# A change to a kernel

A Trainium2 kernel in raw Bass. Each change is traced through the code before it is run; then its result is given, and at the end why.

## The inputs

From the reference program:

~~~python
D_MODEL = 2048
BATCH = 1
SEQ = 256
DEPTH = 1
DEC_BATCH = 8
DEC_SEQ = 8
PAST_LEN = 256
PAGE_SIZE = 128
HEAD_DIM = 128
NSA_HEADS = 8
NSA_KV_HEADS = 2
NSA_GROUP = NSA_HEADS // NSA_KV_HEADS
CMP_LEN = 32
CMP_STRIDE = 16
SEL_BLOCK = 64
SEL_TOP_N = 16
WINDOW = 512
FORCE_BONUS = 1.0e4
MOBA_HEADS = 4
MOBA_BLOCK = 256
MOBA_TOP_K = 3
MEM_HEADS = 4
N_MEM = 256
NSA_Q_BLOCK = 64
MOBA_Q_BLOCK = 32
NSA_WIDTH = NSA_HEADS * HEAD_DIM
NSA_KV_WIDTH = NSA_KV_HEADS * HEAD_DIM
MOBA_WIDTH = MOBA_HEADS * HEAD_DIM
MEM_WIDTH = MEM_HEADS * HEAD_DIM
N_BRANCH = 3
IN_SPLITS = (NSA_WIDTH, 2 * NSA_KV_WIDTH, 2 * NSA_KV_WIDTH, 2 * NSA_KV_WIDTH, 3 * NSA_HEADS, NSA_WIDTH,
             MOBA_WIDTH, 2 * MOBA_WIDTH, MOBA_WIDTH, MEM_WIDTH, MEM_WIDTH, N_BRANCH * D_MODEL)
IN_WIDTH = sum(IN_SPLITS)
RMS_EPS = 1e-6
NEG_INF = -1e30
kernel_name = 'hybrid_nsa_moba_memory_step'
_drawn_inputs = setup_inputs
def setup_inputs(seed: int = 0) -> dict:
    key = jax.random.key(seed)
    ks = jax.random.split(key, 24)
    f32 = jnp.float32
    n_pages = PAST_LEN // PAGE_SIZE
    n_pool = (5 * DEC_BATCH * n_pages + 3) // 4
    win_rows = min(WINDOW, PAST_LEN)
    def nrm(k, shape, scale):
        return jax.random.normal(k, shape, f32) * scale
    page_table = jax.random.permutation(ks[0], n_pool)[:DEC_BATCH * n_pages].reshape(DEC_BATCH, n_pages).astype(jnp.int32)
    return {
        'x_prompt': nrm(ks[1], (BATCH, SEQ, D_MODEL), 1.0),
        'x_sample': nrm(ks[2], (DEC_BATCH, DEC_SEQ, D_MODEL), 1.0),
        'cache_cmp_kv': nrm(ks[3], (DEPTH, n_pool, PAGE_SIZE, 2, NSA_KV_HEADS, HEAD_DIM), 1.0),
        'cache_sel_kv': nrm(ks[4], (DEPTH, n_pool, PAGE_SIZE, 2, NSA_KV_HEADS, HEAD_DIM), 1.0),
        'cache_moba_kv': nrm(ks[5], (DEPTH, n_pool, PAGE_SIZE, 2, MOBA_HEADS, HEAD_DIM), 1.0),
        'cache_win_kv': nrm(ks[6], (DEPTH, DEC_BATCH, win_rows, 2, NSA_KV_HEADS, HEAD_DIM), 1.0),
        'cache_mem_kv': nrm(ks[7], (DEPTH, DEC_BATCH, N_MEM, 2, MEM_HEADS, HEAD_DIM), 1.0),
        'page_table': page_table,
        'mem_prompt': nrm(ks[8], (BATCH, N_MEM, D_MODEL), 1.0),
        'norm_g': 1.0 + nrm(ks[9], (DEPTH, D_MODEL), 0.1),
        'w_in': nrm(ks[10], (DEPTH, D_MODEL, IN_WIDTH), D_MODEL ** -0.5),
        'phi_pos': nrm(ks[11], (DEPTH, 2, CMP_LEN, HEAD_DIM), 0.1),
        'phi_w1': nrm(ks[12], (DEPTH, 2, CMP_LEN, HEAD_DIM, HEAD_DIM), (CMP_LEN * HEAD_DIM) ** -0.5),
        'phi_w2': nrm(ks[13], (DEPTH, 2, HEAD_DIM, HEAD_DIM), HEAD_DIM ** -0.5),
        'mem_norm_g': 1.0 + nrm(ks[14], (DEPTH, D_MODEL), 0.1),
        'w_mem_kv': nrm(ks[15], (DEPTH, D_MODEL, 2 * MEM_WIDTH), D_MODEL ** -0.5),
        'w_br_nsa': nrm(ks[16], (DEPTH, NSA_WIDTH, D_MODEL), NSA_WIDTH ** -0.5),
        'w_br_moba': nrm(ks[17], (DEPTH, MOBA_WIDTH, D_MODEL), MOBA_WIDTH ** -0.5),
        'w_br_mem': nrm(ks[18], (DEPTH, MEM_WIDTH, D_MODEL), MEM_WIDTH ** -0.5),
        'w_out': nrm(ks[19], (DEPTH, D_MODEL, D_MODEL), D_MODEL ** -0.5),
        'final_norm_g': 1.0 + nrm(ks[20], (D_MODEL,), 0.1),
    }
def setup_inputs(seed=0):
    import zlib
    import numpy as np
    out = dict(_drawn_inputs(seed))
    spreads = {}
    factors = {'phi_pos': 5.805}
    for name, (base, spread) in spreads.items():
        noise = np.random.default_rng([zlib.crc32(name.encode()), seed]).standard_normal(out[name].shape)
        drawn = base * np.exp(spread * noise) if base else spread * noise
        out[name] = jnp.asarray(drawn.astype(out[name].dtype))
    for name, factor in factors.items():
        out[name] = (out[name] * factor).astype(out[name].dtype)
    return out
~~~

## The kernel

This version passes the check below. Parts that the changes do not touch are left out, as marked.

~~~python
import numpy as np
import concourse.bass as bass
from concourse import mybir
from contextlib import ExitStack
P = 128
D_MODEL, SEQ, DEC_BATCH, DEC_SEQ, PAST, PAGE = 2048, 256, 8, 8, 256, 128
HD, NSA_H, GROUPS, MOBA_H, MEM_H, N_MEM = 128, 8, 2, 4, 4, 256
REP = NSA_H // GROUPS
CMP_LEN, CMP_STRIDE = 32, 16
N_CMP = SEQ // CMP_STRIDE - 1
EPS = 1e-6
NEG = -1e30
# ... lines 13 to 16 left out
PAGES = PAST // PAGE
KEYS_S = PAST + DEC_SEQ
SEQS = DEC_BATCH + 1
SCALE = HD ** -0.5
W_CMP, W_SEL, W_WIN, W_GN = 1024, 1536, 2048, 2560
W_ZN, W_QB, W_KB, W_ZB, W_QM, W_ZM, W_GM = 2584, 3608, 4120, 5144, 5656, 6168, 6680
NG = 3 * NSA_H
J_K, J_MEM, J_CMP, J_Q, J_PHI, J_V, J_Z, J_G0, J_MRG, J_OUT, J_END = 0, 4, 8, 10, 16, 20, 24, 32, 40, 64, 72
# ... lines 25 to 30 stand in the diff
f32r = mybir.dt.float32r
i32 = mybir.dt.int32
ALU = mybir.AluOpType
ACT = mybir.ActivationFunctionType
AX = mybir.AxisListType.X
class Chain:
    def __init__(self, eng, sem):
# ... lines 38 to 44 left out
    def add(self, ins):
        self.at += 1
        ins.then_inc(self.sem, 1)
# ... lines 48 to 50 left out
    def link(self, ins):
        self.wait(self.add(ins))
    def settle(self):
        self.n, self.at = self.n + self.at, 0
def build(nc, A):
    ctx = ExitStack()
    with ctx:
# ... lines 58 to 72 left out
        w_hi = fixed("w_hi", [P, 2, KB, P], f32r)
        w_lo = fixed("w_lo", [P, 2, KB, P], f32r)
# ... lines 75 to 81 left out
        mask_cmp = fixed("mask_cmp", [P, 2, CMP_STRIDE])
# ... lines 83 to 87 left out
        pages = fixed("pages", [1, DEC_BATCH * PAGES], i32)
        inv = fixed("inv", [P, TOK])
        st = fixed("st", [P, 16])
# ... lines 91 to 100 left out
        Z_, O_, Q_, K_, V_, G_ = F, F + 20480, F + 40960, F + 61440, F + 81920, F + 94208
# ... lines 102 to 109 left out
        cmp_t = at("cmp_t", [P, 2, 2 * SEQS + 1, SEQ], f32, Z_)
# ... lines 111 to 113 left out
        c_hi = at("c_hi", [P, CMP_STRIDE, (2 * SEQS + 1) * CMP_STRIDE], f32r, V_)
        c_lo = at("c_lo", [P, 2 * SEQS + 1, SEQ], f32r, Z_)
        c_lo_pos = at("c_lo_pos", [P, CMP_STRIDE, (2 * SEQS + 1) * CMP_STRIDE], f32r, Z_)
# ... lines 117 to 185 left out
        W, (S0, S1, S2, P0, P1, OB) = bank[:2], bank[2:]
        gate_dram = nc.dram_tensor("gate_scratch", [N_SMP, NG], f32, kind="Internal").ap()
        vc_dram = nc.dram_tensor("vc_scratch", [2 * DEC_BATCH * N_CMP, P], f32, kind="Internal").ap()
# ... lines 189 to 198 left out
        (gains_in, ones_rdy, second_hi, second_lo, next_hi, next_lo, x_squared, m_squared, x_summed, m_summed, ss_done, rms_v, rms_r, hi_x, lo_x, hi_m, lo_m, gn_in, gn_rdy, gn_done, gn_copied,
         consts_in, g_turned, g_tanh, g_rows, pages_in, cmp_in, cmp_in2, c_hi_rdy, c_lo_rdy, c_half, mem_back, pos_in, own_cmp, hid_x, hid_e, hid_rdy, kc_done,
         kc_rdy, im_v, im_r, im_rdy, v_turned, v_rows_rdy, kv_out, gate_wr, gate_rd, vnew_wr, win_wr) = [sem(n) for n in (
             "gains_in ones_rdy second_hi second_lo next_hi next_lo x_squared m_squared x_summed m_summed ss_done rms_v rms_r hi_x lo_x hi_m lo_m gn_in gn_rdy gn_done gn_copied "
             "consts_in g_turned g_tanh g_rows pages_in cmp_in cmp_in2 c_hi_rdy c_lo_rdy c_half mem_back pos_in own_cmp hid_x hid_e hid_rdy kc_done "
             "kc_rdy im_v im_r im_rdy v_turned v_rows_rdy kv_out gate_wr gate_rd vnew_wr win_wr").split()]
# ... lines 205 to 211 left out
        (oz_rdy, oz_hi_rdy, oz_lo_rdy, mrg_rdy, mrg_hi_rdy, mrg_lo_rdy, y_in, y_sums, y_half, y_put, y_pres, y_squared, y_ssd, y_v, y_r, y_turned, y_inv, y_gained, y_rdy, y_wr) = [
            sem(n) for n in ("oz_rdy oz_hi_rdy oz_lo_rdy mrg_rdy mrg_hi_rdy mrg_lo_rdy y_in y_sums y_half y_put y_pres y_squared y_ssd y_v y_r "
                             "y_turned y_inv y_gained y_rdy y_wr").split()]
        dve_chain = sem("dve_chain")
        carrier = sem("carrier")
        block = ctx.enter_context(nc.Block())
        def one(t, idx, n=TOK, first=0):
# ... lines 219 to 234 stand in the diff
                return p_x[:, q, :]
            return flat[:, P:3 * P] if q else flat[:, 0:P]
        pb_past = pb[:, 0:KEYS_S]
        pb_cmp = pb[0:64, 288:288 + N_CMP]
        pb_x = pb[:, 3 * P - DEC_SEQ:5 * P]
        def tokens(queue, n):
# ... lines 241 to 249 left out
        def _(sp):
# ... lines 251 to 261 left out
            def page_of(b, n):
                return sp.value_load(pages[0:1, b * PAGES + n:b * PAGES + n + 1], min_val=0, max_val=A["n_pool"] - 1)
            def compression_page(b, n):
                page = page_of(b, n)
                for c in range(2):
                    sp.dma_start(cmp_t[:, c, 2 * b:2 * b + 2, n * PAGE:(n + 1) * PAGE],
                                 A["cmp_pages"][bass.ds(page, 1), c, :, :, :].rearrange("a p g r -> p (a g) r")).then_inc(cmp_in if b < FIRST_SEQS else cmp_in2, 16)
# ... lines 269 to 321 left out
            def load_values(b):
# ... lines 323 to 330 left out
                for rows, cols in ((slice(0, DEC_SEQ), slice(0, 4 * P)), (slice(P - DEC_SEQ, P), slice(4 * P, 8 * P))):
                    sp.dma_start(vs_new[rows, cols], vnew_dram[b * DEC_SEQ:(b + 1) * DEC_SEQ, cols]).then_inc(vs_in, 16)
                sp.dma_start(vs_new[32:32 + N_CMP, 0:2 * P].rearrange("n (g e) -> n g e", g=GROUPS),
                             vc_dram[2 * b * N_CMP:2 * (b + 1) * N_CMP, :].rearrange("(g n) e -> n g e", g=GROUPS)).then_inc(vs_in, 16)
# ... lines 335 to 366 left out
        def _(pool):
# ... lines 368 to 374 left out
            for dst, name in ((w_phi2, "phi_w2"), (dist, "dist"), (mask_cmp, "mask_cmp"),
                              (vis_cmp, "vis_cmp"), (slopes, "slopes"), (ident, "ident")):
                pool.dma_start(dst[:], A[name]).then_inc(consts_in, 16)
# ... lines 378 to 380 left out
            src = gate_dram.rearrange("(b t) (h k) -> k h t b", t=DEC_SEQ, k=3)
            for k in range(3):
                for h in range(NSA_H):
                    if k == 0:
                        dst = gate_smpc[h * DEC_SEQ:(h + 1) * DEC_SEQ, :]
                    else:
                        r0 = (k - 1) * 64 + h * DEC_SEQ
                        dst = gate_smp[r0:r0 + DEC_SEQ, :]
                    with nc.allow_non_contiguous_dma(reason="few gates"):
                        pool.dma_start(dst, src[k, h]).then_inc(gate_rd, 16)
            for u in range(2):
                pool.wait_ge(mm_done[u], J_MEM + 5)
            pool.dma_start(cmp_t[:, :, 2 * SEQS, :], A["phi_pos"]).then_inc(pos_in, 16)
# ... lines 394 to 399 left out
            pool.wait_ge(v_rows_rdy, 2 + 4)
# ... lines 401 to 406 left out
            pool.wait_ge(v_rows_rdy, 12 + 2)
            pool.dma_start(vnew_dram, v_new[64:P].rearrange("p t d -> p (t d)")).then_inc(vnew_wr, 16)
            pool.wait_ge(vnew_wr, 16)
            for dst, name in ((bias_nsa, "bias_nsa"), (bias_x, "bias_x")):
                pool.dma_start(dst[:], A[name]).then_inc(bias_in, 16)
# ... lines 412 to 435 left out
            with pool.Fori(0, KB // 2 - 1) as k:
                for u in range(2):
# ... lines 438 to 440 left out
                    nc.gpsimd.tensor_tensor(y_ss[:], y_ss[:], y_sq[:, u, :], ALU.add).then_inc(y_sums, 1)
# ... lines 442 to 446 left out
        def _(act):
            def split_hi(u, j):
                act.wait_ge(raw_ready[u], j * 16 + 16)
                act.wait_ge(mm_done[u], j + 1)
                nc.scalar.activation(w_hi[:, u], raw[:, u], ACT.Copy).then_inc(hi_ready[u], 1)
            act.sem_inc(v_rows_rdy, 2)
# ... lines 453 to 467 left out
            def second_high(n):
                k0, k1 = HEAD[n]
                act.wait_ge(second_in[max(n, 1)], 16)
                nc.scalar.activation(w_hi[:, 1, k0:k1], raw[:, 1, k0:k1], ACT.Copy).then_inc(second_hi, 1)
            def next_high(n):
                act.wait_ge(next_in[n], 16)
                nc.scalar.activation(w_hi[:, 0, 4 * n:4 * n + 4], raw[:, 0, 4 * n:4 * n + 4], ACT.Copy).then_inc(next_hi, 1)
# ... lines 475 to 514 left out
            nc.scalar.activation(st[:, 10:12], st[:, 8:10], ACT.Sqrt).then_inc(im_r, 1)
# ... lines 516 to 519 left out
            def turned_v(u, n, idx, m, new):
                act.wait_ge(v_turned, n - 3)
                tb = (P0, P1)[u]
                nc.scalar.activation(v_new[64:P, bass.ds(new, 1), :].rearrange("p a c -> p (a c)"),
                                     tb[64:P, 256:384], ACT.Copy)
                nc.scalar.activation(v_rows[:, :, bass.ds(idx * P, P)],
                                     tb[:, 0:256].rearrange("p (n d) -> p n d", n=2), ACT.Copy).then_inc(v_rows_rdy, 1)
# ... lines 527 to 535 left out
                act.wait_ge(mm_done[n], J_MEM + 5)
            for n in range(2):
                nc.scalar.activation(mem_rows[:, n, :], (S2, OB)[n][:], ACT.Copy, scale=st[:, 10 + n:11 + n]).then_inc(v_rows_rdy, 2)
            act.wait_ge(v_rows_rdy, 2 + 4)
            for n in range(2):
                act.dma_start(A["memv_out"][n * P:(n + 1) * P], mem_rows[:, n, :]).then_inc(v_out[n], 16)
                act.sem_inc(v_out[n], 16)
# ... lines 543 to 559 stand in the diff
                act.wait_ge(hid_x, c + 1)
                nc.scalar.activation(he[:, c, 0:270], hx[:, c, 0:270], ACT.Tanh, scale=0.5).then_inc(hid_e, 1)
            split_hi(0, J_PHI + 1)
# ... lines 563 to 571 stand in the diff
            split_hi(0, J_V)
            hidden_tanh(1)
            act.wait_ge(mm_done[1], J_V + 1)
            for n in range(4):
                act.wait_ge(v_raw_in[n], 16)
                nc.scalar.activation(w_hi[:, 1, 4 * n:4 * n + 4], raw[:, 1, 4 * n:4 * n + 4], ACT.Copy).then_inc(v_hi_rdy, 1)
            act.sem_inc(hi_ready[1], 1)
            act.wait_ge(vcs_ready, 1)
            nc.scalar.activation(vc_rows[0:DEC_BATCH * N_CMP].rearrange("p n e -> p (n e)"), S0[0:DEC_BATCH * N_CMP, 0:2 * P], ACT.Copy).then_inc(vcs_copied, 1)
            act.wait_ge(vcs_copied, 1)
            for n in range(2):
                act.dma_start(vc_dram[n * DEC_BATCH * N_CMP:(n + 1) * DEC_BATCH * N_CMP, :], vc_rows[0:DEC_BATCH * N_CMP, n, :]).then_inc(vcs_wr, 16)
# ... lines 584 to 592 left out
            def prompt_exps(i):
                act.wait_ge(max_rdy, i * 4 + 1)
                for q in range(2):
                    softmax_rows(p_c[:, q, 0:N_CMP], q, nmx[:, q:q + 1])
# ... lines 597 to 605 left out
            def sample_exps(b):
                act.wait_ge(bmax_rdy, b * 2 + 1)
                nc.scalar.activation(pb_past, pb_past, ACT.Exp, bias=nmx[:, 0:1], accum_out=sums[:, 0:1]).then_inc(bexp_done, 1)
                nc.scalar.activation(pb_cmp, S0[0:64, 272:272 + N_CMP], ACT.Exp, bias=nmx[0:64, 1:2],
# ... lines 610 to 622 left out
            for i in range(NSA_H):
                act.wait_ge(pt_ready, i * 3 + 2)
                nc.scalar.activation(pt_ab[:, 1, :], P1[:], ACT.Copy).then_inc(pt_win_copied, 1)
                z_tanh_tile(0, i)
                act.wait_ge(o_ready, i + 1)
                nc.scalar.activation(o_t[:, i, 0:SEQ], OB[:, 0:SEQ], ACT.Copy)
                nc.scalar.activation(o_t[:, i + NSA_H, 0:SEQ], OB[:, SEQ:2 * SEQ], ACT.Copy).then_inc(o_copied, 1)
# ... lines 630 to 638 left out
            for b in range(DEC_BATCH):
# ... lines 640 to 643 left out
                nc.scalar.activation(o_win[:], OB[:, 64:P], ACT.Copy).then_inc(bo_copied, 1)
                nc.scalar.activation(o_t[:, NSA_H:HEADS, SEQ + b * DEC_SEQ:SEQ + (b + 1) * DEC_SEQ].rearrange("p (q h) t -> p q h t", q=2),
                                     OB[:, P:2 * P].rearrange("p (h q t) -> p q h t", q=4, t=DEC_SEQ)[:, 0:2], ACT.Copy).then_inc(bo_copied, 1)
                gate0_tile(1, b)
            def oz_high(h0, h1):
                for h in range(h0, h1):
                    act.wait_ge(oz_rdy, h + 1)
                    nc.scalar.activation(oz_hi[:, h, :], oz[:, h % 2, :], ACT.Copy).then_inc(oz_hi_rdy, 1)
            oz_high(0, 4)
            for k in range(KB // 2):
# ... lines 654 to 660 left out
                for u in range(2):
                    split_hi(u, k * 3 + (J_MRG + 3))
                    act.wait_ge(mrg_rdy, k * 2 + u + 1)
                    nc.scalar.activation(mrg_hi[:, k * 2 + u, :], bt[:, 0, :], ACT.Copy).then_inc(mrg_hi_rdy, 1)
# ... lines 665 to 668 left out
            def gained_half(u, h):
                kb = KB - 2 + u
                act.wait_ge(y_put, 2 * h + u + 1)
                nc.scalar.activation(y_out[:, h, kb, :], y_t[:, kb, h * HALF:(h + 1) * HALF], ACT.Copy, scale=gains[:, 2, kb:kb + 1]).then_inc(y_gained, 1)
# ... lines 673 to 683 left out
            for h in range(2):
# ... lines 685 to 688 left out
                nc.scalar.activation(st[:, 3:5], st[:, 0:2], ACT.Sqrt).then_inc(y_r, 1)
        @block.vector
        def _(dve):
            ch = Chain(dve, dve_chain)
            def split_lo(u, j):
                dve.wait_ge(hi_ready[u], j + 1)
                nc.vector.tensor_tensor(w_lo[:, u], raw[:, u], w_hi[:, u].bitcast(f32), ALU.subtract).then_inc(lo_ready[u], 1)
# ... lines 696 to 702 left out
            def root_input(n, total, v_sem):
                nc.vector.tensor_scalar(rt[:, 0, 0:n], total, 1.0 / D_MODEL, EPS, ALU.mult, ALU.add).then_inc(v_sem, 1)
            def inverse_root(n, out, r_sem, count):
                v, t, y = rt[:, 0, 0:n], rt[:, 1, 0:n], out[:, 0:n]
                dve.wait_ge(r_sem, count)
# ... lines 708 to 712 left out
            def low_part(lo, x, hi, gain, k0, k1, ready, done):
                for kb in range(k0, k1):
                    dve.wait_ge(ready, kb + 1)
                    nc.vector.scalar_tensor_tensor(lo[:, kb, :], x[:, kb, :], gains[:, gain, kb:kb + 1], hi[:, kb, :].bitcast(f32),
                                                   ALU.mult, ALU.subtract).then_inc(done, 1)
            def key_tile(n, bk, j):
                dve.wait_ge(mm_done[n % 2], j + 2)
                nc.vector.tensor_tensor(kv_t[:, 4 + n, :], bk[:, 0:TOK], inv[:], ALU.mult).then_inc(w_free[n % 2], 1)
# ... lines 721 to 723 left out
            def second_low(n):
                k0, k1 = HEAD[n]
                dve.wait_ge(second_hi, n + 1)
                nc.vector.tensor_tensor(w_lo[:, 1, k0:k1], raw[:, 1, k0:k1], w_hi[:, 1, k0:k1].bitcast(f32), ALU.subtract).then_inc(second_lo, 1)
            def next_low(n):
                dve.wait_ge(next_hi, n + 1)
                nc.vector.tensor_tensor(w_lo[:, 0, 4 * n:4 * n + 4], raw[:, 0, 4 * n:4 * n + 4], w_hi[:, 0, 4 * n:4 * n + 4].bitcast(f32),
                                        ALU.subtract).then_inc(next_lo, 1)
            def add_quarter(sq, n, squared, summed):
                dve.wait_ge(squared, n + 1)
                nc.vector.tensor_tensor(sq[:, 0:4], sq[:, 0:4], sq[:, 4 * n:4 * n + 4], ALU.add).then_inc(summed, 1)
                dve.wait_ge(summed, n)
            def add_last(sq, total, summed):
                nc.vector.tensor_tensor(sq[:, 0:2], sq[:, 0:2], sq[:, 2:4], ALU.add).then_inc(summed, 1)
                dve.wait_ge(summed, 4)
                nc.vector.tensor_tensor(total, sq[:, 0, :], sq[:, 1, :], ALU.add).then_inc(summed, 1)
# ... lines 740 to 757 left out
            gained(w_gn[:], slice(0, KB), NGP).then_inc(gn_rdy, 1)
# ... lines 759 to 795 left out
            nc.vector.tensor_scalar(st[:, 8:10], P1[:, N_MEM:N_MEM + 2], 1.0 / D_MODEL, EPS, ALU.mult, ALU.add).then_inc(im_v, 1)
            inverse_root(N_MEM, inv_m, rms_r, 2)
            split_lo(0, J_MEM + 1)
            v, y, t = st[:, 8:10], st[:, 10:12], st[:, 12:14]
            dve.wait_ge(im_v, 1)
            dve.wait_ge(im_r, 1)
            ch.link(nc.vector.reciprocal(y, y))
            ch.link(nc.vector.scalar_tensor_tensor(t, y, -0.5, y, ALU.mult, ALU.mult))
            ch.link(nc.vector.tensor_tensor(t, t, v, ALU.mult))
            nc.vector.scalar_tensor_tensor(y, t, 1.5, y, ALU.add, ALU.mult).then_inc(im_rdy, 1)
            ch.settle()
            dve.wait_ge(g_tanh, 1)
            nc.vector.tensor_scalar(gate_rows[:], gate_rows[:], 0.5, 0.5, ALU.mult, ALU.add).then_inc(g_rows, 1)
# ... lines 809 to 827 left out
            for k in range(2):
                for u in range(2):
                    dve.wait_ge(mm_done[u], J_CMP + k + 2)
                    ch.link(nc.vector.tensor_tensor(kv_t[:, 2 * k + u, :], W[u][:, 0:TOK], inv[:], ALU.mult))
                    dve.sem_inc(w_free[u], 1)
                    rows = kv_t[:, 2 * k + u, 0:SEQ].rearrange("p (g n s) -> p g s n", g=PAGES, s=CMP_STRIDE)
                    nc.vector.tensor_copy(cmp_t[:, k, 2 * DEC_BATCH + u, :].rearrange("p (g s n) -> p g s n", g=PAGES, s=CMP_STRIDE),
                                          rows).then_inc(own_cmp, 1)
                    split_lo(u, J_CMP + k + 1)
            ch.settle()
            def query_tile(u, j, slot):
# ... lines 839 to 865 stand in the diff
                nc.vector.tensor_tensor(hid[:, c, :], hx[:, c, 0:270], he[:, c, 0:270], ALU.mult).then_inc(hid_rdy, 1)
            for k in range(4):
                query_tile(0, J_PHI + k, q_t[:, 12 + k, :])
                if k == 2:
                    hidden_in(0)
                    hidden_out(0)
# ... lines 872 to 882 stand in the diff
            for n in range(4):
                dve.wait_ge(v_hi_rdy, n + 1)
                nc.vector.tensor_tensor(w_lo[:, 1, 4 * n:4 * n + 4], raw[:, 1, 4 * n:4 * n + 4], w_hi[:, 1, 4 * n:4 * n + 4].bitcast(f32),
                                        ALU.subtract).then_inc(v_lo_rdy, 1)
            dve.wait_ge(v_lo_rdy, 4)
            dve.sem_inc(lo_ready[1], 1)
            dve.wait_ge(kc_done, 1)
            nc.vector.tensor_copy(kc[:].rearrange("p s n -> p (s n)"), S2[:, 0:270]).then_inc(kc_rdy, 1)
            dve.wait_ge(kv_out, 32)
            dve.wait_ge(smp_saved, 2)
            for g in range(GROUPS):
                own = S2[:, (2 * DEC_BATCH + g) * N_CMP:(2 * DEC_BATCH + g + 1) * N_CMP]
                nc.vector.tensor_copy(kv_t[:, 3 + g, TOK - N_CMP:TOK], own)
                nc.vector.tensor_copy(kv_t[:, 4 + g, SEQ:SEQ + N_CMP], own).then_inc(kc_rdy, 1)
            def prompt_softmax(i):
# ... lines 898 to 900 left out
                nc.vector.tensor_tensor(p_c[:, 0, 0:N_CMP], S0[:, 0:N_CMP], mask_cmp[:, 0, 0:N_CMP], ALU.add)
                ch.link(nc.vector.tensor_tensor(p_c[:, 1, 0:N_CMP], S0[:, 384 + N_CMP:384 + 2 * N_CMP], mask_cmp[:, 1, 0:N_CMP], ALU.add))
                nc.vector.reduce_max(nmx[:, 0:2], p_c[:, :, 0:N_CMP], AX, negate=True).then_inc(max_rdy, 1)
                ch.link(nc.vector.scalar_tensor_tensor(p_sel[:], dist[:, 128:512], slope, S0[:, N_CMP:384 + N_CMP], ALU.mult, ALU.add))
# ... lines 905 to 907 left out
                ch.link(nc.vector.scalar_tensor_tensor(p_win[:], dist[:, 128:512], slope, S1[:, 0:384], ALU.mult, ALU.add))
                nc.vector.reduce_max(nmx[:, 4:5], p_win[:, 0:128], AX, negate=True)
                nc.vector.reduce_max(nmx[:, 5:6], p_win[:, 128:384], AX, negate=True).then_inc(max_rdy, 1)
                if i % REP == 0:
                    nc.vector.tensor_copy(vc_g[0:N_CMP, :], S1[0:N_CMP, 384:512]).then_inc(vc_rdy, 1)
                dve.wait_ge(s_ready, i * 3 + 3)
                if i < MOBA_H:
                    ch.link(nc.vector.scalar_tensor_tensor(p_x[:].rearrange("p q n -> p (q n)")[:, 0:384],
                                                           dist[:, 128:512], slope_x, S2[:, 0:384], ALU.mult, ALU.add))
                    nc.vector.reduce_max(nmx[:, 6:7], cross_rows(i, 0), AX, negate=True)
                    nc.vector.reduce_max(nmx[:, 7:8], cross_rows(i, 1), AX, negate=True).then_inc(max_rdy, 1)
                else:
                    ch.link(nc.vector.scalar_tensor_tensor(p_x[:].rearrange("p q n -> p (q n)"),
                                                           dist[:], slope_x, S2[:],
                                                           ALU.mult, ALU.add))
                    nc.vector.reduce_max(nmx[:, 6:8], p_x[:], AX, negate=True).then_inc(max_rdy, 1)
                dve.wait_ge(exp_done, i * 8 + 6)
                ch.link(nc.vector.reciprocal(rsc[:, 0:6], sums[:, 0:6]))
# ... lines 926 to 928 left out
                scale_p(p_c[:, 0, 0:N_CMP], 0, 0, 0)
                scale_p(p_c[:, 1, 0:N_CMP], 1, 1, 0)
# ... lines 931 to 935 left out
                ch.link(nc.vector.reciprocal(rsc[:, 6:8], sums[:, 6:8]))
                nc.vector.tensor_scalar_mul(cross_rows(i, 0), cross_rows(i, 0), rsc[:, 6:7])
                nc.vector.tensor_scalar_mul(cross_rows(i, 1), cross_rows(i, 1), rsc[:, 7:8]).then_inc(p_ready, 1)
            def sample_softmax(b):
                dve.wait_ge(bs_ready, b * 2 + 1)
                nc.vector.reduce_max(nmx[0:64, 1:2], S0[0:64, 272:272 + N_CMP], AX, negate=True)
                ch.link(nc.vector.tensor_tensor_reduce(out=pb_past, in0=S0[:, 0:KEYS_S], in1=bias_nsa[:], scale=1.0,
                                                       scalar=NEG, op0=ALU.add, op1=ALU.max, accum_out=st[:, 2:3]))
                nc.vector.tensor_scalar_mul(nmx[:, 0:1], st[:, 2:3], -1.0).then_inc(bmax_rdy, 1)
# ... lines 945 to 947 left out
                nc.vector.tensor_scalar_mul(nmx[:, 2:3], st[:, 3:4], -1.0).then_inc(bmax_rdy, 1)
# ... lines 949 to 975 left out
            def z_gated(u, i):
                slot = z_t[:, i * 2 + u, :]
                dve.wait_ge(z_tanh, i * 2 + (u + 1))
                nc.vector.scalar_tensor_tensor(slot, z_tmp[:], 1.0, slot, ALU.add, ALU.mult).then_inc(z_done, 1)
            dve.wait_ge(vcs_wr, 32)
            for i in range(NSA_H):
# ... lines 982 to 985 left out
                nc.vector.tensor_copy(pt_x[:].rearrange("p n q -> p (n q)")[:, 0:cols], S2[:, 0:cols]).then_inc(pt_copied, 1)
# ... lines 987 to 1002 left out
            for b in range(DEC_BATCH):
# ... lines 1004 to 1013 left out
                nc.vector.tensor_copy(o_rows[:].rearrange("p n c -> p (n c)"), OB[:, 0:2 * P]).then_inc(brow_copied, 1)
# ... lines 1015 to 1019 left out
                nc.vector.tensor_tensor(o_t[:, 0:NSA_H, SEQ + b * DEC_SEQ:SEQ + (b + 1) * DEC_SEQ],
                                        OB[:, 0:64].rearrange("p (h t) -> p h t", t=DEC_SEQ),
                                        o_win[:].rearrange("p (h t) -> p h t", t=DEC_SEQ), ALU.add).then_inc(bo_copied, 1)
                gate0_scaled(1, b)
                split_lo(1, b + (J_G0 + 1))
            def oz_split(h0, h1):
                for h in range(h0, h1, 2):
# ... lines 1027 to 1031 left out
                    for u in range(2):
                        dve.wait_ge(oz_hi_rdy, h + u + 1)
                        nc.vector.tensor_tensor(oz_lo[:, h + u, :], oz[:, u, :], oz_hi[:, h + u, :].bitcast(f32),
                                                ALU.subtract).then_inc(oz_lo_rdy, 1)
# ... lines 1036 to 1038 left out
            for k in range(KB // 2):
# ... lines 1040 to 1046 left out
                for u in range(2):
# ... lines 1048 to 1058 left out
                    nc.vector.tensor_tensor(bt[:, 0, :], bt[:, 0, :], bt[:, 2, :], ALU.add).then_inc(mrg_rdy, 1)
                    split_lo(u, k * 3 + (J_MRG + 3))
                    dve.wait_ge(mrg_hi_rdy, k * 2 + (u + 1))
                    nc.vector.tensor_tensor(mrg_lo[:, k * 2 + u, :], bt[:, 0, :], mrg_hi[:, k * 2 + u, :].bitcast(f32),
                                            ALU.subtract).then_inc(mrg_lo_rdy, 1)
            def out_block(u, k):
                dve.wait_ge(mm_done[u], k + (J_OUT + 2))
                nc.vector.scalar_tensor_tensor(one(y_t, k * 2 + u), W[u][:, 0:TOK], 0.5, one(y_t, k * 2 + u), ALU.mult,
                                               ALU.add).then_inc(w_free[u], 1)
# ... lines 1068 to 1076 left out
            def half_added(u, h):
                slot = y_t[:, KB - 2 + u, h * HALF:(h + 1) * HALF]
                bk = ((P0, P1), (S2, OB))[h][u]
# ... lines 1080 to 1093 left out
            def mean(h):
                dve.wait_ge(y_ssd, h + 1)
                nc.vector.tensor_scalar(v, S0[:, 256 * h:256 * h + 2], 1.0 / D_MODEL, EPS, ALU.mult, ALU.add).then_inc(y_v, 1)
            def newton(h):
# ... lines 1098 to 1104 left out
                for n in range(2):
                    nc.vector.tensor_scalar_mul(y_diag[:, n, :], ident[:], st[:, 3 + n:4 + n]).then_inc(y_turned, 1)
# ... lines 1107 to 1123 left out
            nc.vector.tensor_tensor(y_sum[:, 0, :], y_sum[:, 0, :], y_last[:, 1, :], ALU.add).then_inc(y_pres, 1)
# ... lines 1125 to 1142 left out
        def _(pe):
# ... lines 1144 to 1158 left out
            def turn_value(u, n, blocks):
                pe.wait_ge(v_rows_rdy, n + 1)
# ... lines 1161 to 1195 left out
            for n in range(4):
                pe.wait_ge(next_lo, n + 1)
                for kb in range(4 * n, 4 * n + 4):
                    nc.tensor.matmul(S0[:, 0:TOK], w_hi[:, 0, kb, :], h_hi[:, kb, :], start=(kb == 0), stop=False)
                    nc.tensor.matmul(S0[:, 0:TOK], w_hi[:, 0, kb, :], h_lo[:, kb, :], start=False, stop=False)
                    mm = nc.tensor.matmul(S0[:, 0:TOK], w_lo[:, 0, kb, :], h_hi[:, kb, :], start=False, stop=(kb == KB - 1))
            mm.then_inc(mm_done[0], 1)
            part(1, 1, h_hi, h_lo, TOK, ALL, S1, spare=True)
            part(0, 2, h_hi, h_lo, TOK, PART_A, S2, spare=True)
            pe.wait_ge(x_summed, 5)
            nc.tensor.matmul(P1[:, 0:TOK], ones[:], x_ss[:], start=True, stop=True).then_inc(ss_done, 1)
            part(0, 2, h_hi, h_lo, TOK, PART_B, S2, spare=True)
            part(0, 2, h_hi, h_lo, TOK, PART_C, S2, spare=True)
            part(1, 2, h_hi, h_lo, TOK, ALL, OB, spare=True)
# ... lines 1210 to 1218 left out
            for m, first in enumerate((0, P, TOK - P)):
                mm = nc.tensor.matmul(P0[:, m * P:m * P + NGP], v_tmp[:, 0, first:first + P], fold[:], start=True, stop=True)
# ... lines 1221 to 1235 left out
            for t in range(4):
                u, j = t % 2, J_MEM + 2 + t // 2
                pe.wait_ge(lo_ready[u], j + 2)
                for i in range(4):
                    kb = 4 * t + i
                    high, low = (w[:, u, 4 * i:4 * i + 4, :].rearrange("p k c -> p (k c)") for w in (w_hi, w_lo))
                    for n in range(2):
                        out, rows = (S2, OB)[n], slice(n * P, (n + 1) * P)
                        nc.tensor.matmul(out[:], m_hi[:, kb, rows], high, start=(kb == 0), stop=False)
                        nc.tensor.matmul(out[:], m_lo[:, kb, rows], high, start=False, stop=False)
                        mm = nc.tensor.matmul(out[:], m_hi[:, kb, rows], low, start=False, stop=(kb == KB - 1))
                mm.then_inc(mm_done[u], 1)
            for j in range(J_CMP, J_CMP + 2):
                for u in range(2):
                    part(u, j, h_hi, h_lo, TOK, ALL)
# ... lines 1251 to 1274 stand in the diff
            pe.wait_ge(hid_rdy, 1)
            nc.tensor.matmul(S2[:, 0:270], w_phi2[:, 0, :], hid[:, 0, :], start=True, stop=True).then_inc(kc_done, 1)
            def turn_pair(k):
                for u in range(2):
                    pe.wait_ge(w_free[u], k + (J_V + 2))
                    turn_value(u, k * 2 + (u + 4), 3)
            def first_value_pair():
                part(0, J_V, h_hi, h_lo, TOK, ALL)
                pe.wait_ge(hid_rdy, 2)
                for n in range(2):
                    rows = hid[:, 1, n * DEC_BATCH * N_CMP:(n + 1) * DEC_BATCH * N_CMP]
                    mm = nc.tensor.matmul(S0[0:DEC_BATCH * N_CMP, n * P:(n + 1) * P], rows, w_phi2[:, 1, :], start=True, stop=True)
                mm.then_inc(vcs_ready, 1)
                pe.wait_ge(w_free[1], J_V + 1)
                for kb in ALL:
                    if kb % 4 == 0:
                        pe.wait_ge(v_lo_rdy, kb // 4 + 1)
                    nc.tensor.matmul(W[1][:, 0:TOK], w_hi[:, 1, kb, :], h_hi[:, kb, :], start=(kb == 0), stop=False)
                    nc.tensor.matmul(W[1][:, 0:TOK], w_hi[:, 1, kb, :], h_lo[:, kb, :], start=False, stop=False)
                    mm = nc.tensor.matmul(W[1][:, 0:TOK], w_lo[:, 1, kb, :], h_hi[:, kb, :], start=False, stop=(kb == KB - 1))
# ... lines 1295 to 1300 left out
            def prompt_scores(i):
# ... lines 1302 to 1304 left out
                c0 = N_CMP + P
                nc.tensor.matmul(S0[:, 0:c0], q_t[:, i, 0:P], flat[:, k0 - N_CMP:k0 + P], start=True, stop=True)
                nc.tensor.matmul(S0[:, c0:c0 + SEQ + N_CMP], q_t[:, i, P:SEQ], flat[:, k0:k0 + SEQ + N_CMP],
# ... lines 1308 to 1310 left out
                if i % REP == 0:
                    mm = nc.tensor.matmul(S1[0:N_CMP, 384:512], hid[:, 1, (2 * DEC_BATCH + g) * N_CMP:(2 * DEC_BATCH + g + 1) * N_CMP],
# ... lines 1313 to 1315 left out
                if i >= MOBA_H:
                    nc.tensor.matmul(S2[:, 0:P], q_t[:, i + NSA_H, 0:P], kv_t[:, i + 8, P:SEQ], start=True, stop=True)
                nc.tensor.matmul(S2[:, c1 - P:c1], q_t[:, i + NSA_H, 0:P], kv_t[:, i + 8, 0:P], start=True, stop=True)
                nc.tensor.matmul(S2[:, c1:c1 + SEQ], q_t[:, i + NSA_H, P:SEQ], kv_t[:, i + 8, 0:SEQ],
                                 start=True, stop=True).then_inc(s_ready, 1)
            def prompt_turn(i):
                if i == 0:
                    pe.wait_ge(v_rows_rdy, 12 + 2)
                for n, (bk, p) in enumerate(((P0, p_sel), (P1, p_win))):
                    pe.wait_ge(p_ready, i * 3 + (n + 1))
                    nc.tensor.transpose(bk[:, 384:512], p_c[:, n, :], ident[:])
                    for m in range(3):
                        mm = nc.tensor.transpose(bk[:, m * P:(m + 1) * P], p[:, m * P:(m + 1) * P], ident[:])
                    mm.then_inc(pt_ready, 1)
                pe.wait_ge(p_ready, i * 3 + 3)
                if i < MOBA_H:
                    flat = p_x[:].rearrange("p q n -> p (q n)")
                    for m in range(3):
                        mm = nc.tensor.transpose(S2[:, m * P:(m + 1) * P], flat[:, m * P:(m + 1) * P], ident[:])
# ... lines 1335 to 1516 left out
def kernel(**inputs):
# ... lines 1518 to 1563 left out
    pos = np.zeros((P, 2, PAST), np.float32)
# ... lines 1565 to 1609 left out
~~~

## The check

Each version is built for the chip and then run in the instruction-level simulator with its race detector on. The run must end, and the outputs must be finite and agree with the reference within bounds. A version can fail by a data race, a semaphore race, a deadlock, NaN or inf, wrong values, a read of memory that it has not written, or a refusal by the build. The simulator fills memory that was never written with NaN and refuses most reads of bytes that still belong to an earlier tile. The race detector takes semaphore waits and drains, with what follows from them, as order. Queue order serves between TensorE's matmuls and transposes, except in the row-tile case below; on another engine it does not order a compute instruction's write after an earlier compute instruction's read, whatever the distance. It also counts as data races, when nothing orders them, two engines on one PSUM bank and 32-partition quadrant, reads included; two matmuls from different row tiles of one tiling mode into one bank and quadrant; and two Pool instructions in which different Q7 cores both read or both write the same 16 partitions, the cores being counted from each operand's start partition. A wait on an engine's compute instruction covers its earlier compute instructions. Most reads of SBUF or PSUM bytes last written under another tensor's name are refused, padding included.

## Change 1, to the kernel above

~~~diff
--- before.py
+++ after.py
@@ -25,6 +25,8 @@
 NGP = 32
 FIRST_SEQS = 5
 HALF = TOK // 2
+CMP_USED = 2 * SEQS * CMP_STRIDE + CMP_LEN // CMP_STRIDE
+CMP_COLS = 2 * SEQS * N_CMP + CMP_LEN // CMP_STRIDE
 OUT_PARTS = ((0, 0, 2), (0, 2, 6), (0, 6, 8), (0, 8, 12), (0, 12, 16), (1, 0, 4), (1, 4, 8), (1, 8, 12), (1, 12, 14), (1, 14, 16))
 HEAD = ((0, 2), (2, 4), (4, 8), (8, 12), (12, 16))
 f32 = mybir.dt.float32
@@ -219,16 +221,23 @@
             return t[:, bass.ds(idx, 1), first:first + n].rearrange("p a c -> p (a c)")
         def positions(half):
             return slice(0, CMP_STRIDE) if half is None else slice(half * CMP_STRIDE // 2, (half + 1) * CMP_STRIDE // 2)
-        def raw_blocks(c, q0, q1, half):
-            return cmp_t[:, c, q0:q1, :].rearrange("p q (g s n) -> p (q g) s n", g=PAGES, s=CMP_STRIDE)[:, :, positions(half), :]
-        def by_position(t, q0, q1, half):
-            return t[:, positions(half), q0 * CMP_STRIDE:q1 * CMP_STRIDE].rearrange("p s (q n) -> p q s n", n=PAGE // CMP_STRIDE)
-        def low_blocks(c, q0, q1, half):
+        def raw_blocks(c, q0, q1, half, g):
+            return cmp_t[:, c, q0:q1, :].rearrange("p q (g s n) -> p g q s n", g=PAGES, s=CMP_STRIDE)[:, g, :, positions(half), :]
+        def block_columns(t, q0, q1, half, g):
+            columns = t[:, positions(half), 2:2 + CMP_STRIDE * 2 * SEQS].rearrange("p s (g n q) -> p g q s n", g=PAGES, q=2 * SEQS)
+            return columns[:, g, q0:q1]
+        def raw_pos(c, half):
+            return cmp_t[:, c, 2 * SEQS, 0:PAGE].rearrange("p (s n) -> p s n", s=CMP_STRIDE)[:, positions(half), 0:2]
+        def pos_columns(t, half, m):
+            return t[:, positions(half), m * CMP_USED:m * CMP_USED + 2]
+        def low_blocks(c, q0, q1, half, g):
             if c == 1:
-                return by_position(c_lo_pos, q0, q1, half)
-            return c_lo[:, q0:q1, :].rearrange("p q (g s n) -> p (q g) s n", g=PAGES, s=CMP_STRIDE)
-        def high_blocks(q0, q1, half):
-            return by_position(c_hi, q0, q1, half)
+                return block_columns(c_lo_pos, q0, q1, half, g)
+            return c_lo[:, q0:q1, :].rearrange("p q (g s n) -> p g q s n", g=PAGES, s=CMP_STRIDE)[:, g]
+        def low_pos(c, half, m):
+            if c == 1:
+                return pos_columns(c_lo_pos, half, m)
+            return c_lo[:, 2 * SEQS, 0:PAGE].rearrange("p (s n) -> p s n", s=CMP_STRIDE)[:, :, 0:2]
         def cross_rows(i, q):
             flat = p_x[:].rearrange("p q n -> p (q n)")
             if i >= MOBA_H:
@@ -543,17 +552,20 @@
             with act.Fori(0, J_PHI - J_CMP - 2) as k:
                 for u in range(2):
                     split_hi(u, k + (J_CMP + 1))
-            def cmp_high(c, q0, q1, half=None):
-                src, dst = raw_blocks(c, q0, q1, half), high_blocks(q0, q1, half)
-                nc.scalar.activation(dst, src, ACT.Copy).then_inc(c_hi_rdy, 1)
+            def cmp_high(c, q0, q1, half=None, pos=True):
+                if pos:
+                    for m in range(2):
+                        nc.scalar.activation(pos_columns(c_hi, half, m), raw_pos(c, half), ACT.Copy)
+                nc.scalar.activation(block_columns(c_hi, q0, q1, half, 0), raw_blocks(c, q0, q1, half, 0), ACT.Copy)
+                nc.scalar.activation(block_columns(c_hi, q0, q1, half, 1), raw_blocks(c, q0, q1, half, 1), ACT.Copy).then_inc(c_hi_rdy, 1)
             act.wait_ge(cmp_in, 16 * PAGES * 2 * FIRST_SEQS)
-            cmp_high(0, 0, 2 * FIRST_SEQS)
+            cmp_high(0, 0, 2 * FIRST_SEQS, pos=False)
             for u in range(2):
                 split_hi(u, J_PHI - 1)
             act.wait_ge(cmp_in2, 16 * PAGES * 2 * (DEC_BATCH - FIRST_SEQS))
             act.wait_ge(own_cmp, 4)
             act.wait_ge(pos_in, 16)
-            cmp_high(0, 2 * FIRST_SEQS, 2 * SEQS + 1)
+            cmp_high(0, 2 * FIRST_SEQS, 2 * SEQS)
             split_hi(0, J_PHI)
             split_hi(1, J_PHI)
             def hidden_tanh(c):
@@ -563,9 +575,9 @@
             split_hi(1, J_PHI + 1)
             split_hi(0, J_PHI + 2)
             act.wait_ge(c_half, 1)
-            cmp_high(1, 0, 2 * SEQS + 1, 0)
+            cmp_high(1, 0, 2 * SEQS, 0)
             split_hi(1, J_PHI + 2)
-            cmp_high(1, 0, 2 * SEQS + 1, 1)
+            cmp_high(1, 0, 2 * SEQS, 1)
             split_hi(0, J_PHI + 3)
             hidden_tanh(0)
             split_hi(1, J_PHI + 3)
@@ -839,27 +851,40 @@
                 dve.wait_ge(mm_done[u], j + 2)
                 nc.vector.scalar_tensor_tensor(slot, W[u][:, 0:TOK], SCALE, inv[:], ALU.mult, ALU.mult).then_inc(w_free[u], 1)
                 split_lo(u, j + 1)
-            def cmp_low(c, q0, q1, count, half=None):
-                src, high, dst = raw_blocks(c, q0, q1, half), high_blocks(q0, q1, half), low_blocks(c, q0, q1, half)
+            def cmp_low(c, q0, q1, count, half=None, pos=True):
                 dve.wait_ge(c_hi_rdy, count)
-                nc.vector.tensor_tensor(dst, src, high.bitcast(f32), ALU.subtract).then_inc(c_lo_rdy, 1)
+                if pos:
+                    for m in range(2 if c else 1):
+                        nc.vector.tensor_tensor(low_pos(c, half, m), raw_pos(c, half), pos_columns(c_hi, half, m).bitcast(f32), ALU.subtract)
+                for g in range(PAGES):
+                    src, high, dst = raw_blocks(c, q0, q1, half, g), block_columns(c_hi, q0, q1, half, g), low_blocks(c, q0, q1, half, g)
+                    ins = nc.vector.tensor_tensor(dst, src, high.bitcast(f32), ALU.subtract)
+                ins.then_inc(c_lo_rdy, 1)
             with dve.Fori(0, J_PHI - J_Q - 2) as k:
                 for u in range(2):
                     query_tile(u, k + J_Q, one(q_t, k * 2 + u))
-            cmp_low(0, 0, 2 * FIRST_SEQS, 1)
+            cmp_low(0, 0, 2 * FIRST_SEQS, 1, pos=False)
             for u in range(2):
                 query_tile(u, J_PHI - 2, q_t[:, 8 + u, :])
-            cmp_low(0, 2 * FIRST_SEQS, 2 * SEQS + 1, 2)
+            cmp_low(0, 2 * FIRST_SEQS, 2 * SEQS, 2)
             for u in range(2):
                 query_tile(u, J_PHI - 1, q_t[:, 10 + u, :])
             def hidden_in(c):
                 first, second = ((S0, P0), (S1, P1))[c]
                 rows = hx[:, c, 0:270].rearrange("p (q n) -> p q n", n=N_CMP)
-                ch.link(nc.vector.tensor_copy(st[:, c:c + 1], first[:, 288:289]))
-                ch.link(nc.vector.tensor_scalar_add(rows, first[:, 0:288].rearrange("p (q n) -> p q n", n=CMP_STRIDE)[:, :, 0:N_CMP], st[:, c:c + 1]))
-                ch.link(nc.vector.tensor_copy(st[:, c:c + 1], second[:, 289:290]))
-                nc.vector.scalar_tensor_tensor(rows, second[:, 0:288].rearrange("p (q n) -> p q n", n=CMP_STRIDE)[:, :, 1:CMP_STRIDE],
-                                               st[:, c:c + 1], rows, ALU.add, ALU.add).then_inc(hid_x, 1)
+                def by_row(bk, first):
+                    return bk[:, first:first + 270].rearrange("p (n q) -> p q n", q=2 * SEQS)
+                ch.link(nc.vector.tensor_copy(st[:, c:c + 1], first[:, 0:1]))
+                ch.link(nc.vector.tensor_scalar_add(rows, by_row(first, 2), st[:, c:c + 1]))
+                ch.link(nc.vector.tensor_copy(st[:, c:c + 1], second[:, 271:272]))
+                ins = nc.vector.scalar_tensor_tensor(rows, by_row(second, 0), st[:, c:c + 1], rows, ALU.add, ALU.add)
+                if c == 0:
+                    for m, low in enumerate((S2, OB)):
+                        ch.link(ins)
+                        ch.link(nc.vector.tensor_copy(st[:, c:c + 1], low[:, 288 + m:289 + m]))
+                        blocks = low[:, 0:288].rearrange("p (q n) -> p q n", n=CMP_STRIDE)[:, :, m:m + N_CMP]
+                        ins = nc.vector.scalar_tensor_tensor(rows, blocks, st[:, c:c + 1], rows, ALU.add, ALU.add)
+                ins.then_inc(hid_x, 1)
             def hidden_out(c):
                 dve.wait_ge(hid_e, c + 1)
                 ch.link(nc.vector.tensor_scalar(he[:, c, 0:270], he[:, c, 0:270], 0.5, 0.5, ALU.mult, ALU.add))
@@ -872,11 +897,11 @@
                 dve.wait_ge(mm_done[1], J_PHI + k + 2)
                 dve.sem_inc(w_free[1], 1)
                 if k == 1:
-                    cmp_low(1, 0, 2 * SEQS + 1, 3, 0)
+                    cmp_low(1, 0, 2 * SEQS, 3, 0)
                 if k < 3:
                     split_lo(1, J_PHI + k + 1)
                 if k == 1:
-                    cmp_low(1, 0, 2 * SEQS + 1, 4, 1)
+                    cmp_low(1, 0, 2 * SEQS, 4, 1)
                 if k == 3:
                     hidden_in(1)
                     hidden_out(1)
@@ -1251,24 +1276,26 @@
             with pe.Fori(0, J_PHI - J_Q) as k:
                 for u in range(2):
                     part(u, k + J_Q, h_hi, h_lo, TOK, ALL)
-            used = 2 * SEQS * CMP_STRIDE + CMP_LEN // CMP_STRIDE
             n = PAGE // CMP_STRIDE
-            runs = -(-used // n)
+            runs = -(-CMP_USED // n)
+            pe.wait_ge(v_rows_rdy, 2 + 4)
             low = c_lo[:].rearrange("p q (g s n) -> p s (q g) n", g=PAGES, s=CMP_STRIDE)
             for k in range(4):
                 part(0, J_PHI + k, h_hi, h_lo, TOK, ALL)
                 c, m = k // 2, k % 2
                 out = ((S0, P0), (S1, P1))[c][m]
                 pe.wait_ge(lo_ready[1], J_PHI + k + 2)
+                columns = slice(0, CMP_COLS) if m == 0 else slice(2 * SEQS + 2, 2 * SEQS + 2 + CMP_COLS)
                 for s in range(CMP_STRIDE):
                     if m == 0 and s % 8 == 0:
                         pe.wait_ge(c_lo_rdy, 2 * c + s // 8 + 1 if c else 2)
-                    nc.tensor.matmul(out[:, 0:used], w_hi[:, 1, s, :], c_hi[:, s, 0:used], start=(s == 0), stop=False, skip_group_check=True)
+                    nc.tensor.matmul(out[:, 0:CMP_COLS], w_hi[:, 1, s, :], c_hi[:, s, columns], start=(s == 0), stop=False)
                     if c == 0:
-                        nc.tensor.matmul(out[:, 0:runs * n].rearrange("p (q n) -> p q n", n=n), w_hi[:, 1, s, :], low[:, s, 0:runs], start=False, stop=False, skip_group_check=True)
+                        nc.tensor.matmul((S2, OB)[m][:, 0:runs * n].rearrange("p (q n) -> p q n", n=n), w_hi[:, 1, s, :], low[:, s, 0:runs],
+                                         start=(s == 0), stop=(s == CMP_STRIDE - 1))
                     else:
-                        nc.tensor.matmul(out[:, 0:used], w_hi[:, 1, s, :], c_lo_pos[:, s, 0:used], start=False, stop=False, skip_group_check=True)
-                    mm = nc.tensor.matmul(out[:, 0:used], w_lo[:, 1, s, :], c_hi[:, s, 0:used], start=False, stop=(s == CMP_STRIDE - 1), skip_group_check=True)
+                        nc.tensor.matmul(out[:, 0:CMP_COLS], w_hi[:, 1, s, :], c_lo_pos[:, s, columns], start=False, stop=False)
+                    mm = nc.tensor.matmul(out[:, 0:CMP_COLS], w_lo[:, 1, s, :], c_hi[:, s, columns], start=False, stop=(s == CMP_STRIDE - 1))
                     if k == 1 and s == 7:
                         mm.then_inc(c_half, 1)
                 mm.then_inc(mm_done[1], 1)
~~~

### Trace

1. The diff, hunk by hunk.
- Constants: `CMP_USED` = 2·9·16 + 2 = 290, `CMP_COLS` = 18·15 + 2 = 272.
- Helpers: `c_hi` and `c_lo_pos` get a new column order (g n q) from column 2; position columns sit at 0:2 and 290:292; `c_lo` keeps its order.
- Act `cmp_high`: up to four copies per call into `c_hi`, one `c_hi_rdy` increment.
- DVE `cmp_low`: several subtracts into `c_lo` or `c_lo_pos`, one `c_lo_rdy` increment.
- DVE `hidden_in`: new column offsets in S0, P0, S1, P1; new reads of S2 and OB for c = 0; `hid_x` moves to the last instruction.
- DVE call sites: q1 falls from 19 to 18.
- PE: new wait `v_rows_rdy` ≥ 6; outputs 272 wide; the c = 0 low matmuls move to S2 and OB as their own groups.

2. Layout of `c_hi`. Each position row holds 19·16 = 304 columns. Blocks fill 2:290, with column = 2 + g·144 + n·18 + q = 2 + 18·blk + q, blk = 8g + n. Position copies fill 0:2 (m = 0) and 290:292 (m = 1). For m = 0 the matmul reads 0:272: two position columns, then blocks 0 to 14. For m = 1 it reads 20:292: blocks 1 to 15 (20 = 2 + 18), then the position columns at output 270 and 271. Every column read lies in 0:292, all written under the name `c_hi` once the second `cmp_high` call is done.

3. Do the DVE offsets match? `by_row(first, 2)` takes 2:272 as (n q) with q = 18, n = 15: blocks 0 to 14. `first[:, 0:1]` is position n = 0, formerly column 288 (q = 18, g = 0, n = 0). `by_row(second, 0)` takes 0:270, blocks 1 to 15, as the old `1:CMP_STRIDE` did. `second[:, 271:272]` is position n = 1, formerly 289. `raw_pos` reads row 18, columns 0:128, as (s n) with n = 8 and keeps n 0:2, which is g = 0. The indices agree with the old terms.

4. The low part for c = 0. `runs` = ceil(290/8) = 37, output 0:296 of S2 (k = 0) or OB (k = 1), within 512 columns. Column = 16q + blk; run 36 is row 18, g = 0, n 0 to 7, giving 288:296. DVE reads `low[:, 288 + m:289 + m]` and blocks m:m+15 of 0:288. With m = 0 that is S2 blocks 0 to 14 and position 0; with m = 1 it is OB blocks 1 to 15 and position 1. The sum of terms is unchanged.

5. Who writes run 36 of `c_lo`? The matmul reads `low[:, s, 0:runs]`, which includes `c_lo[:, 18, s*8 + n]` for n = 0 to 7. The old call `cmp_low(0, 2 * FIRST_SEQS, 2 * SEQS + 1, 2)` wrote all of row 18. Now the block writes stop at q1 = 18, covering rows 0 to 17, and `low_pos` writes only `[:, :, 0:2]` of row 18's first page. Elements n = 2 to 7 get no write under the name `c_lo`.

6. What last wrote those bytes? `c_lo` and `cmp_t` both start at `Z_`. A `c_lo` row is 256·4 = 1024 bytes, so row 18 lies at Z_ + 18432 to 19455. In `cmp_t` of shape [P, 2, 19, 256] the same bytes are `cmp_t[:, 0, 18, :]`, written by `pool.dma_start(cmp_t[:, :, 2 * SEQS, :], A["phi_pos"])`. So for s = 0 the bytes Z_ + 18440 to 18463 (n 2 to 7) were last written as `cmp_t` and are read by TensorE as `c_lo`. The check refuses most reads of bytes last written under another tensor's name, padding included, so the fact that output columns 290:296 are never used does not help. This occurs at k = 0, s = 0, in the second matmul, on every schedule. No printed line writes them as `c_lo` afterwards.

7. Earlier hazards on Act. Call one (`pos=False`) writes q 0:10 for g = 0 and 1, disjoint element sets. Call two follows `cmp_in2`, `own_cmp` ≥ 4 and `pos_in` ≥ 16, and writes 0:2, 290:292 and q 10:18. All operands have at most three free dimensions: [q, s, n]. The increment is on the last copy, and a wait on an engine's compute instruction covers its earlier compute instructions. `c_hi_rdy` counts stay 1, 2, 3, 4.

8. The in-place subtract on DVE. With c = 0, `low_pos` overwrites the bytes `raw_pos` reads, in one instruction; `range(2 if c else 1)` runs it once, so no second read sees the altered values. Act's reads of `raw_pos(0)` precede it through `dve.wait_ge(c_hi_rdy, count)` with count 2. The g = 0 and g = 1 subtracts touch separate pages. `c_lo_rdy` still reaches 1, 2, 3, 4, and PE waits for 2, then 3 and 4.

9. `c_lo_pos` for c = 1. It spans Z_ to Z_ + 19455 (16·304·4), the c = 0 half only, so the raw c = 1 data at Z_ + 19456 onward survive. Columns 0:292 of each position are written before the reads 0:272 and 20:292, gated by `c_lo_rdy` 3 and 4. The overwrite follows `dve.wait_ge(mm_done[1], J_PHI + k + 2)` at k = 1, attached to the last matmul of k = 1. The Trainium skill, TensorE: Matmul & The Clock Gate, states that matmuls complete in program order, so the OB reads of `low` are finished by then.

10. S2 and OB as new outputs. Their latest earlier readers are the Act copies into `mem_rows`, each with `then_inc(v_rows_rdy, 2)` on top of `act.sem_inc(v_rows_rdy, 2)`: 2, 4, 6. The new `pe.wait_ge(v_rows_rdy, 2 + 4)` orders the matmuls behind both, and the later increments come after PE turns values, so the count of 6 has one meaning. Each bank has its own `start=(s == 0)`; the groups in `out` and in S2 or OB interleave across different banks, so no written-bits are cleared for the other.

11. DVE reads of S2 and OB. `hidden_in(0)` runs at k = 2, after the k = 1 wait on `mm_done[1]`. The next PE write to S2 waits on `hid_rdy` ≥ 1, raised after those reads through `hid_x` and `hid_e`. Each `ins` is linked once, and the last carries `hid_x` alone. Rewriting `st[:, c:c + 1]` follows `ch.link(ins)`. The body of `Chain.wait` is left out.

12. Weighing. Indices, counts and bank order close in steps 2 to 4 and 7 to 11. The one open fault is steps 5 and 6: the first low matmul reads six floats per position of `c_lo` row 18 that still belong to `cmp_t`. It is certain on every schedule and comes before any output is compared. The forecast is a refused read of another tile's data.

Verdict before the run: it reads memory that it has not written, or goes out of bounds (chance of passing: 6 in 100).

### Result

The version read memory that it had not written, or went out of bounds.

~~~text
RuntimeError: Attempt to read data for sbuf tensor c_lo_88 (id: 46) accessed memory that's potentially conflicting with
  - cmp_t_83 (line 69, 
~~~

## Trying a fix

Steps 5 and 6 found it: `c_lo_88` (id 46) is the tensor read, and `cmp_t_83`, given line 69 before the message is cut, the older owner. A repair must write row 18's elements 2 to 7 as `c_lo`; a narrower read would complicate the accumulation group.

~~~diff
--- before.py
+++ after.py
@@ -857,4 +857,8 @@
                     for m in range(2 if c else 1):
                         nc.vector.tensor_tensor(low_pos(c, half, m), raw_pos(c, half), pos_columns(c_hi, half, m).bitcast(f32), ALU.subtract)
+                    if c == 0:
+                        pad = c_lo[:, 2 * SEQS, 0:PAGE].rearrange("p (s n) -> p s n", s=CMP_STRIDE)[:, :, 2:PAGE // CMP_STRIDE]
+                        filled = c_hi[:, :, 2:PAGE // CMP_STRIDE].bitcast(f32)
+                        nc.vector.tensor_tensor(pad, filled, filled, ALU.subtract)
                 for g in range(PAGES):
                     src, high, dst = raw_blocks(c, q0, q1, half, g), block_columns(c_hi, q0, q1, half, g), low_blocks(c, q0, q1, half, g)
~~~

The added subtract writes zeros under the name `c_lo` to all six missing elements at each of 16 positions. Its source, `c_hi` columns 2 to 7, is written and covered by `c_hi_rdy`; `c_lo_rdy` follows it, so TensorE reads after it. No count or space changes. The positions in elements 0 and 1 stay untouched. What remains is a second fault that the refused read hid, perhaps in left-out lines or the new use of S2 and OB. Chance of passing: 82 in 100.

The patched version passed the check.

The run confirms that writing the six missing elements per position as `c_lo` is enough for the check; the patched version was not run on a chip. The patch only quiets the check: its zeros reach only output columns nobody reads, so no value that the kernel uses changes. It takes back no part of the change and gives up only one extra Vector instruction ahead of `c_lo_rdy`.

## Why change 1 failed

The deciding rule is the check's own: most reads of bytes last written under another tensor's name are refused, padding included, and this matmul's read of `c_lo` is one of them. Before the change, `cmp_low(0, 2 * FIRST_SEQS, 2 * SEQS + 1, 2)` wrote the whole of row 18 as `c_lo`, which protected the rounded-up `runs`. By the code a chip would not be harmed (not run): the elements feed only columns 290:296 of S2 and OB, while `hidden_in` reads 0:288 and `288 + m`.

On a chip. Only the checker objects to this; by the code and the pages no harm to the result on a chip follows (not run).

The trace in hindsight. Steps 5 and 6 decided it, and they hold.

Step 10's "the count of 6 has one meaning" rested partly on left-out Act and PE lines around `turned_v` and `turn_value`; step 11 rested on the left-out `Chain.wait`. The patched version keeps both sets of lines, and its pass settles them for the simulator only. It also keeps the column layout of steps 2 to 4. The trace named no second fault, and the run showed none.

To carry over. When a change narrows the writes into a tensor that overlays another at the same address, list every element its readers still cover, including a count rounded up such as `runs`, and confirm each was last written under the reader's name.
